# A change to a kernel

A Trainium2 kernel in raw Bass. Each change is traced through the code before it is run; then its result is given, and at the end why.

## The inputs

From the reference program:

~~~python
D_MODEL = 2048
BATCH = 1
SEQ = 256
DEPTH = 1
HEAD_DIM = 64
MIX_WIDTH = D_MODEL
SWA_WIDTH = 3 * MIX_WIDTH // 8
SWA_HEADS = SWA_WIDTH // HEAD_DIM
SWA_KV_HEADS = SWA_HEADS // 3
SWA_GROUP = SWA_HEADS // SWA_KV_HEADS
WINDOW = 128
SWA_BLOCK = 128
REL_BUCKETS = 32
REL_MAX_DIST = 128
GLA_WIDTH = 3 * MIX_WIDTH // 8
GLA_HEADS = 4
GLA_DV = GLA_WIDTH // GLA_HEADS
GLA_DK = GLA_DV // 2
GLA_LOWRANK = 16
GLA_CHUNK = 64
GATE_NORMALIZER = 16.0
GATE_LOG_MIN = -1.0
SB_WIDTH = MIX_WIDTH - SWA_WIDTH - GLA_WIDTH
SB_HEADS = SB_WIDTH // HEAD_DIM
SB_BLOCK = 128
D_FF = 4 * D_MODEL
RMS_EPS = 1e-6
NEG_INF = -1e30
PROJ_SIZES = (
    SWA_WIDTH, SWA_KV_HEADS * HEAD_DIM, SWA_KV_HEADS * HEAD_DIM,
    GLA_HEADS * GLA_DK, GLA_HEADS * GLA_DK, GLA_WIDTH, GLA_WIDTH, GLA_LOWRANK,
    SB_WIDTH, SB_WIDTH, SB_WIDTH,
)
PROJ_WIDTH = sum(PROJ_SIZES)
CTX_LEN = 256
GRID_W = 64
N_MIXERS = 3
MIXER_NA = 0
MIXER_GMLP = 1
MIXER_CONV = 2
NA_HEADS = 16
WIN_H = 8
WIN_W = 16
def setup_inputs(seed=0):
    out = dict(first_inputs(seed))
    for name, value in second_inputs(seed + 1).items():
        if name != "x":
            out[name + "_2"] = value
    return out
def setup_inputs(seed=0):
    import zlib
    import numpy as np
    out = dict(_drawn_inputs(seed))
    spreads = {}
    factors = {'swa_sinks': 4.052,
     'gla_gate_b': 4.154,
     'gla_norm': 3.685,
     'sb_out_norm': 2.789,
     'norm_mix_g_2': 8.0,
     'b_ada_2': 3.089,
     'na_q_g_2': 8.0,
     'na_k_g_2': 8.0,
     'na_rpb_2': 8.0,
     'ffn_conv_b_2': 27.274,
     'norm_ffn_g_2': 5.202}
    for name, (base, spread) in spreads.items():
        noise = np.random.default_rng([zlib.crc32(name.encode()), seed]).standard_normal(out[name].shape)
        drawn = base * np.exp(spread * noise) if base else spread * noise
        out[name] = __import__('jax').numpy.asarray(drawn.astype(out[name].dtype))
    for name, factor in factors.items():
        out[name] = (out[name] * factor).astype(out[name].dtype)
    return out
~~~

## The kernel

This version passes the check below. Parts that the changes do not touch are left out, as marked.

~~~python
import math
from contextlib import ExitStack, contextmanager
import numpy as np
import concourse.bass as bass
from concourse import mybir
F32 = mybir.dt.float32
F32R = mybir.dt.float32r
ACT = mybir.ActivationFunctionType
ALU = mybir.AluOpType
AXX = mybir.AxisListType.X
P = 128
S = 256
RT = S // P
D = 2048
KC = D // P
HD = 64
SWA_W = 768
DK, DV, LR, CH = 96, 192, 16, 64
SB_W = 512
NH, NHD = 16, 128
GRID, WIN_W = 64, 16
FFN = 5504
FC = FFN // P
EPS = 1e-6
# ... lines 25 to 27 left out
ADA_N = 8
CTX_G = 3
# ... lines 30 to 35 left out
RING = 4
U_IN = 0
U_OUT = U_IN + 8 * len(PANELS_IN)
U_MLP = U_OUT + 8 * 4
# ... lines 40 to 51 left out
def shape_constants():
# ... lines 53 to 64 left out
    first = np.clip(qc - WIN_W // 2, 0, GRID - WIN_W)
# ... lines 66 to 77 left out
C_ADAB, C_GATEB, C_CONV = 114, 210, 214
NCOLS = C_CONV + 4 * 2 * FC
NROWS_DMA = len(COLS0) + 2 + 8 + 8
AHEAD = 2
NA_SCALE = float(NHD) ** -0.5
# ... lines 83 to 89 stand in the diff
    def mark(self, ins):
        ins.then_inc(self.sem, 1)
        self.n += 1
    def wait(self, back=0):
        value = self.n - back
        for var, per in self.turns:
            value = var * per + value
        self.eng.wait_ge(self.sem, value)
    def done(self, ins):
        self.mark(ins)
        self.wait()
    @contextmanager
    def loop(self, start, end, per):
        enter = self.n
        self.n = enter - start * per
        at = self.n
        with self.eng.Fori(start, end) as var:
            self.turns.append((var, per))
            yield var
            self.turns.pop()
        assert self.n - at == per, f"{self.n - at} steps in a turn"
        self.n = enter + (end - start) * per
def program(nc, t, out):
    ctx = ExitStack()
    with ctx:
        def sb(name, shape, dt=F32):
            return ctx.enter_context(nc.sbuf_tensor(name, shape, dt))
        def sem(name):
            return ctx.enter_context(nc.semaphore(name))
# ... lines 119 to 121 left out
        ahi = sb("ahi", [P, KC, 2 * S], F32R)
        alo = sb("alo", [P, KC, 2 * S], F32R)
        x = sb("x", [P, RT, D])
        cst = sb("cst", [P, NCONST])
        cols = sb("cols", [P, NCOLS])
        mods = sb("mods", [P, 96])
        modc = sb("modc", [P, 48])
# ... lines 129 to 131 left out
        ps = ctx.enter_context(nc.psum_tensor("ps", [P, 8, 512], F32))
        G = [ps[:, 0:2, :], ps[:, 2:4, :]]
        Gf = [g.rearrange("p a b -> p (a b)") for g in G]
        X = [ps[:, 4 + b, :] for b in range(4)]
# ... lines 136 to 138 left out
        def area(first, *shape):
            n = int(np.prod(shape))
            v = arena[:, first:first + n]
            if len(shape) == 1:
                return v
            names = "abcd"[:len(shape)]
            return v.rearrange(f"p ({' '.join(names)}) -> p {' '.join(names)}",
                               **{names[i]: shape[i] for i in range(len(shape) - 1)})
        ident, ones = C("ident"), C("ones")
# ... lines 148 to 163 left out
        xs = area(0, RT, D)
# ... lines 165 to 171 left out
        nfin = area(11008, D)
        ctxr = area(13056, RT, D)
# ... lines 174 to 186 left out
        gb = area(14976, D)
        gdiag = area(4096, D)
        gdiag2, gb2 = area(9472, D), area(11520, D)
        turned_f = area(8448, 2, 2, S)
        tmp = area(4096, 1024)
        held = area(5120, 1024)
        cvt = area(6144, 1024)
        negsink, sink = stat[:, 0:12], stat[:, 12:24]
        smax, snm, sden, ses = (stat[:, 24 + 24 * i:48 + 24 * i] for i in range(4))
# ... lines 196 to 201 stand in the diff
        nst = sb("nst", [P, 48])
        coefs = sb("coefs", [P, 48])
        bias_dram = nc.dram_tensor("swa_bias_scratch", [12, P, S], F32, kind="Internal").ap()
        tab_dram = nc.dram_tensor("na_table_scratch", [112, GRID, P], F32, kind="Internal").ap()
        eb_dram = nc.dram_tensor("na_bias_scratch", [P, 16 * 384], F32, kind="Internal").ap()
        raw_full = [sem(f"raw_full{i}") for i in range(RING)]
        hi_done, lo_done = sem("hi_done"), sem("lo_done")
        unit_used = sem("unit_used")
        drained = [sem("drained0"), sem("drained1")]
        act_step, dve_step, pool_step = sem("act_step"), sem("dve_step"), sem("pool_step")
        x_in, cst_in, small_in, rows_in = sem("x_in"), sem("cst_in"), sem("small_in"), sem("rows_in")
        colT, cols_ok = sem("colT"), sem("cols_ok")
        a_f = sem("a_f")
        ss_a, rstd_ok, xs_ok, turned, a_hi, a_lo = (sem(n) for n in
                                                    ("ss_a", "rstd_ok", "xs_ok", "turned", "a_hi", "a_lo"))
        ft_mm, ft_ok, ft_out, bm_in, bm_ok = (sem(n) for n in ("ft_mm", "ft_ok", "ft_out", "bm_in", "bm_ok"))
        in_ready = sem("in_ready")
        lr_ok = [sem(f"lr_ok{i}") for i in range(RING)]
        w_s, w_t, w_nm, w_p, w_tr, w_pt, w_o, w_out_ok = (sem("swa_" + n) for n in
            ("scores", "logits", "max", "exp", "turned", "pt", "pv", "out"))
        gla = {n: sem("gla_" + n) for n in ("gate", "l", "b", "eb", "ki", "d", "ke", "turn", "kend", "sc",
                                            "scm", "intra", "ic", "ds", "st", "inter", "add")}
        sbs = {n: sem("sb_" + n) for n in ("z", "l", "p", "c", "arg", "w", "o", "out")}
# ... lines 225 to 230 stand in the diff
        tab_ok, tab_out, e_in, e_out, nf_in, ctx_in = (sem(n) for n in
            ("tab_ok", "tab_out", "e_in", "e_out", "nf_in", "ctx_in"))
        ctx_rs, ctx_ok = sem("ctx_rs"), sem("ctx_ok")
        cond_ok, coef_ok = sem("cond_ok"), sem("coef_ok")
        n_eh, n_s, n_t, n_nm, n_p, n_pn, n_tr, n_pt, n_o, n_oc = (sem("na_" + n) for n in
            ("bias", "scores", "logits", "max", "exp", "probs", "turned", "pt", "pv", "out"))
        n_sq, n_nsum, n_rs, n_norm = (sem("na_" + n) for n in ("sq", "nsum", "rs", "norm"))
        gb_mm, gb_ok, gb_rd = sem("gb_mm"), sem("gb_ok"), sem("gb_rd")
        x_done, stored = sem("x_done"), sem("stored")
        f_a, f_v, f_h = sem("f_a"), sem("f_v"), sem("f_h")
        D0_IN, D1_IN = 10, 6
        D_OUT = (D0_IN + 2, D1_IN + 2)
        D_MLP = (D_OUT[0] + 16, D_OUT[1] + 16)
# ... lines 244 to 266 left out
        def _(sp):
# ... lines 268 to 271 left out
            def wide(u0, j, w, src, kk=2):
                dst = raw[:, j % RING, :].rearrange("p (k n) -> p k n", n=512)[:, 0:kk, 0:w]
# ... lines 274 to 278 left out
            for n, (name, c0, w) in enumerate(PANELS_IN):
                for j in range(8):
                    u = 8 * n + j
                    if name == "BV0":
                        if u >= RING:
                            sp.wait_ge(lo_done, u - RING + 1)
                        dst = raw[:, j % RING, :].rearrange("p (k n) -> p k n", n=512)
# ... lines 286 to 291 left out
            def out_unit(n, j):
                k = 2 * ORDER_OUT[j]
                cs = slice(512 * n, 512 * n + 512) if isinstance(n, int) else bass.ds(n * 512, 512)
                wide(n * 8 + U_OUT, j, 512, w_o[:, k:k + 2, cs])
            for n in range(2):
                for j in range(8):
# ... lines 298 to 301 left out
                    for i in range(4 * (8 * n + j - 7), 4 * (8 * n + j - 6)) if 7 <= 8 * n + j < 15 else ():
                        h, half = i // 2, i % 2
                        first = (7 * h + 1 - half) * GRID * P + GRID - 1
                        src = bass.AP(tab_dram.tensor, first, [[P - 1, GRID], [GRID * P, 6], [1, GRID]])
# ... lines 306 to 320 left out
            with sp.Fori(1, 9) as i:
                for j in range(12):
                    first = (D, 0, 2 * D)[j // 4]
# ... lines 324 to 347 left out
            with sp.Fori(0, 2) as n:
                for j in range(12):
                    kk = 1 if j % 6 == 5 else 2
# ... lines 351 to 357 stand in the diff
        @block.gpsimd
        def _(pool):
            own = Steps(pool, pool_step)
            pool.sem_inc(f_h, AHEAD)
            own.mark(pool.memset(colrow, 0.0))
# ... lines 363 to 366 left out
            pool.dma_start(bias_dram, fT[0:12, :].unsqueeze(1).to_broadcast([12, P, S])).then_inc(ft_out, 16)
            pool.wait_ge(ft_out, 16)
            pool.wait_ge(turned, 8)
# ... lines 370 to 381 left out
            for n in (0, 3, 1, 2):
                pool.wait_ge(turned, 8 + (EARLY if n in (0, 3) else 8))
                cs = slice(512 * n, 512 * n + 512)
# ... lines 385 to 400 left out
            pool.dma_start(nfin, bass.AP(t["norm_final"].tensor, 0, [[0, P], [1, D]])).then_inc(nf_in, 16)
            pool.dma_start(ctxr, t["ctx_2"].rearrange("b (r p) d -> p (b r) d", p=P)).then_inc(ctx_in, 16)
# ... lines 403 to 405 left out
            for e in range(4, 8):
                ada_load(ADA_N - 1, e)
            def turn(e, off):
                n = (3, 4, 5).index(e)
                for at in range(8):
                    pool.wait_ge(a_hi, TURN_AT[e] + 2 * at + 2)
                    pool.wait_ge(a_f, KC * n + 2 * at + 2)
# ... lines 413 to 421 stand in the diff
                    pool.wait_ge(ada_done, i * 8 + (64 + q - 1))
                    pool.dma_start(ada2[:, q % 2, :, :],
# ... lines 424 to 432 left out
            def hidden(pair, n_local, nc_, down):
# ... lines 434 to 437 left out
                dst = (slice(None), bass.ds(n_local * 4, nc_), slice(S, 2 * S))
                rows_ = p_.rearrange("p (c t) -> p c t", t=S)
# ... lines 440 to 451 left out
        def _(act):
# ... lines 453 to 483 left out
            def split(u0, j, w=1024, extra=None):
                s = j % RING
                act.wait_ge(raw_full[s], u0 * 4 + 16 * (j // RING + 1))
                if extra:
                    act.wait_ge(*extra)
                if not (isinstance(u0, int) and u0 + j < RING):
                    act.wait_ge(unit_used, u0 + (j - RING + 1))
                a, b = (v[:, s, :] for v in (whi, raw))
                if w < 1024:
                    a, b = (v.rearrange("p (k n) -> p k n", n=512)[:, 0:2, 0:w] for v in (a, b))
                act.activation(a, b, ACT.Copy).then_inc(hi_done, 1)
            def rms_rows(n, rows, junk):
                own.done(act.activation(junk, rows, ACT.Square, accum_out=ssum[:, 2 * n:2 * n + 1]))
                act.wait_ge(ss_a, ROW_NORMS.index(n) + 1)
                own.done(act.activation(rstd[:, 2 * n:2 * n + 2], ssum[:, 2 * n:2 * n + 2], ACT.Ln, scale=1.0 / D, bias=EPS))
                act.activation(rstd[:, 2 * n:2 * n + 2], rstd[:, 2 * n:2 * n + 2], ACT.Exp, scale=-0.5)\
                    .then_inc(rstd_ok, 1)
                act.wait_ge(rstd_ok, ROW_NORMS.index(n) + 1)
            def turn(e, off, gain, shift=None, order=range(8), at_=range(8)):
                for at in at_:
                    act.wait_ge(turned, 8 * e + at + 1)
                    for c in range(2):
                        k = 2 * order[at] + c
                        z = X[at % 4][:, c * S:c * S + S]
                        b = shift(k) if shift else 0.0
                        act.activation(ahi[:, k, off:off + S], z, ACT.Identity, scale=gain(k), bias=b).then_inc(a_hi, 1)
# ... lines 510 to 566 left out
            def gla_a(n):
# ... lines 568 to 575 left out
                if n == 8:
# ... lines 577 to 579 left out
                    last = g1[0:DK].rearrange("p h (c t) -> p h c t", t=CH)[:, :, :, CH - 1]
# ... lines 581 to 644 left out
            def panel_squares(n):
                act.wait_ge(drained[n % 2], (D0_IN, D1_IN)[n % 2] + n // 2 + 1)
                for r in range(RT):
                    own.done(act.activation(area(3072, 512), x[:, r, 512 * n:512 * n + 512], ACT.Square,
                                            accum_out=psq[:, r, n:n + 1]))
            g_mlp = lambda k: cols[:, 16 + k:17 + k]
            for n in range(4):
                for j in range(4, 12):
                    split(U_OUT, 8 * n + j)
                    if n and j == 9:
                        turn(2, 0, g_mlp, at_=range(2 * n - 2, 2 * n))
                        panel_squares(n - 1)
# ... lines 657 to 663 stand in the diff
                        if j % 8 == 3:
                            q = j // 8 - 1
                            act.wait_ge(unit_used, g * 64 + i * 16 + (U_MLP + 8 * q + 8))
                            act.activation(relu, Gf[q], ACT.Relu).then_inc(drained[q], 1)
                            act.wait_ge(drained[q], g * 4 + i + (D_OUT[q] + 1))
                            act.wait_ge(hid_v, g * 4 + i * 2 + (q + AHEAD))
# ... lines 670 to 694 stand in the diff
                    act.wait_ge(n_nm, a + 1)
                    act.activation(pr[:, m % 2, :], pr[:, m % 2, :], ACT.Exp, bias=nst[:, 4 + m:5 + m],
                                   accum_out=nst[:, 8 + m:9 + m]).then_inc(n_p, 1)
                if 1 <= m <= 4:
# ... lines 699 to 702 left out
                    act.activation(pT[:, T % 2, :], X[2], ACT.Copy).then_inc(n_pt, 1)
            def inv_rms(i, r):
# ... lines 705 to 707 left out
                act.activation(v, X[2], ACT.Ln, scale=1.0 / NHD, bias=EPS).then_inc(n_rs, 1)
                act.wait_ge(n_rs, i * 6 + (2 * r + 1 + AHEAD))
                act.activation(v, v, ACT.Exp, scale=-0.5).then_inc(n_rs, 1)
            def na_turn(i, first):
                u0 = i * 12 + U_NA
                for m in range(12):
                    if not (first and m == 0):
                        split(u0, m + 3)
                    if m == 0 and not first:
                        act.wait_ge(unit_used, u0)
                        act.activation(vv, Gf[1].rearrange("p (c t) -> p c t", t=S), ACT.Copy).then_inc(drained[1], 1)
                    if not first:
                        attend_a(i, m)
                    if m == 4:
# ... lines 722 to 727 stand in the diff
                    if m == 8:
                        act.wait_ge(unit_used, u0 + 8)
                        act.activation(nsq[:, 0:512], X[0], ACT.Square).then_inc(n_sq, 1)
# ... lines 731 to 735 left out
            split(U_WO, 3)
            act.wait_ge(unit_used, U_WO)
            act.activation(vv, Gf[1].rearrange("p (c t) -> p c t", t=S), ACT.Copy).then_inc(drained[1], 1)
# ... lines 739 to 741 left out
            for k in range(KC):
                act.activation(ahi[:, k, S:2 * S], oT[:, k, :], ACT.Copy).then_inc(a_hi, 1)
# ... lines 744 to 750 stand in the diff
            turn(5, 0, lambda k: coefs[:, 32 + k:33 + k], lambda k: mods[:, 48 + k:49 + k])
            act.preload_act_table_set("silu_and_others")
            def conv_a(pair, q, nc_, used):
                act.wait_ge(unit_used, used)
                dst = (held, cvt)[q]
                act.wait_ge(f_h, pair * 3 + AHEAD)
                for c in range(nc_):
                    at = C_CONV + q * FC + c
                    ins = act.activation(dst[:, S * c:S * c + S], Gf[q][:, S * c:S * c + S], ACT.Identity,
                                         scale=cols[:, bass.ds(pair * 4 + (at + 4 * FC), 1)],
                                         bias=cols[:, bass.ds(pair * 4 + at, 1)])
# ... lines 762 to 785 left out
        def _(dve):
# ... lines 787 to 791 left out
            def split(u0, j, w=1024):
                s = j % RING
                dve.wait_ge(hi_done, u0 + (j + 1))
                a, b, c = wlo[:, s, :], raw[:, s, :], f(whi[:, s, :])
                if w < 1024:
                    a, b, c = (v.rearrange("p (k n) -> p k n", n=512)[:, 0:2, 0:w] for v in (a, b, c))
                dve.tensor_tensor(a, b, c, ALU.subtract).then_inc(lo_done, 1)
            def ss_rows(n, rows, junk):
                dve.tensor_tensor_reduce(junk, rows, rows, 1.0, 0.0, ALU.mult, ALU.add,
                                         ssum[:, 2 * n + 1:2 * n + 2]).then_inc(ss_a, 1)
            def scale_rows(n, dst, rows):
                dve.wait_ge(rstd_ok, ROW_NORMS.index(n) + 1)
                dve.tensor_scalar(dst, rows, rstd[:, 2 * n + 1:2 * n + 2], None, ALU.mult).then_inc(xs_ok, 1)
            def turn(e, off, gain, shift=None, order=range(8), at_=range(8)):
                for at in at_:
                    dve.wait_ge(a_hi, TURN_AT[e] + 2 * at + 2)
                    if shift and (at >= 2 or e == 4):
                        dve.wait_ge(a_lo, TURN_AT[e] + 2 * at - 2)
                    for c in range(2):
                        k = 2 * order[at] + c
                        z = X[at % 4][:, c * S:c * S + S]
                        hi = f(ahi[:, k, off:off + S])
                        if shift:
                            dve.tensor_scalar(turned_f[:, at % 2, c, :], z, gain(k), shift(k), ALU.mult, ALU.add)\
                                .then_inc(a_f, 1)
                        else:
                            dve.scalar_tensor_tensor(out=alo[:, k, off:off + S], in0=z, scalar=gain(k), in1=hi,
                                                     op0=ALU.mult, op1=ALU.subtract).then_inc(a_lo, 1)
# ... lines 820 to 932 left out
                    dve.tensor_tensor(m, m, ps[p0:p0 + CH, 4:6, 0:384], ALU.add).then_inc(gd["add"], 1)
# ... lines 934 to 949 left out
            def finish_v(part, n):
# ... lines 951 to 976 left out
                if part == "gate":
                    half = slice(384 * n, 384 * n + 384)
# ... lines 979 to 1008 left out
            def add_panel(n, q, used, done):
                dve.wait_ge(unit_used, used)
                v = x[:, :, 512 * n:512 * n + 512] if isinstance(n, int) else x[:, :, bass.ds(n * 512, 512)]
                dve.tensor_tensor(v, v, G[q], ALU.add).then_inc(done, 1)
            g_mlp = lambda k: cols[:, 16 + k:17 + k]
            for n in range(4):
                for j in range(4, 12):
                    split(U_OUT, 8 * n + j)
                    if n and j == 9:
                        turn(2, 0, g_mlp, at_=range(2 * n - 2, 2 * n))
                dve.wait_ge(x_again, 64)
                add_panel(n, n % 2, U_OUT + 8 * n + 8, drained[n % 2])
            turn(2, 0, g_mlp, at_=range(6, 8))
            dve.wait_ge(psq_ok, 1)
# ... lines 1023 to 1035 stand in the diff
                    return dve.tensor_scalar(acc, piece, sc, None, ALU.mult)
                return dve.scalar_tensor_tensor(out=acc, in0=piece, scalar=sc, in1=acc, op0=ALU.mult, op1=ALU.add)
            def ada_slot(s, ks, cx):
                for k in ks:
# ... lines 1040 to 1043 left out
                    if k:
                        own.wait(1 if cx else 0)
                    own.mark(ada_term(s, k, piece, accL, 0, k == 0))
                    if cx:
                        if k:
                            own.wait(1)
                        own.mark(ada_term(s, k, piece, accC, 16, k == 0))
# ... lines 1051 to 1057 stand in the diff
                    for j in range(4, 20):
                        split(u0, j)
                        slot = 16 * i + j - 4
                        ada_slot(s, [k for k in range(16) if 27 * k // 15 == slot], cx)
                        if j % 8 == 3:
                            q = j // 8 - 1
                            if up:
                                dve.wait_ge(hid_a, g * 4 + (2 * i + q + 1))
                                dve.tensor_tensor(alo[:, 8 * i + 4 * q:8 * i + 4 * q + 4, S:2 * S],
                                                  sqr.rearrange("p (c t) -> p c t", t=S),
# ... lines 1068 to 1110 stand in the diff
                    dve.sem_inc(gb_ok, 1)
                if m == 4:
                    dve.wait_ge(gb_mm, 1)
                    dve.tensor_copy(gb[:, 0:1536].rearrange("p (a b) -> p a b", a=3), ps[:, 5:8, :]).then_inc(gb_rd, 1)
                if m == 8:
                    dve.wait_ge(gb_mm, 2)
                    dve.tensor_copy(gb[:, 1536:D], X[1]).then_inc(gb_rd, 1)
            KG, QG = cols[:, R_KG:R_KG + 1], cols[:, R_QG:R_QG + 1]
# ... lines 1119 to 1150 left out
            def ada_tail(i, slot):
                ks = ([3 * slot + c for c in range(3)] if slot < 4 else [8 + slot] if slot < 8 else
                      [16 + 4 * (slot - 8) + c for c in range(4)])
                for kk in ks:
                    s, k = divmod(kk, 16)
                    q = kk // 4
                    if k % 4 == 0:
                        dve.wait_ge(ada_in[q % 2], i * 64 + (16 * 16 + 16 * (q // 2) + 16))
                    ins = ada_term(s, k, ada2[:, q % 2, k % 4, :], (acc2, acc3[:, :])[s], 0, k == 0)
                    if k % 4 == 3:
                        ins.then_inc(ada_done, 1)
                        dve.wait_ge(ada_done, i * 8 + (64 + q + 1))
                    else:
                        own.done(ins)
            def ada_out(i, s):
                dve.wait_ge(ada_mm, i * 2 + (ADA_N + s + 1))
                dve.tensor_copy(mods[:, bass.ds(i * 6 + (48 + 3 * s), 3)], X[1][:, 4 * s:4 * s + 3]).then_inc(ada_col, 1)
            def na_turn(i, first):
                u0 = i * 12 + U_NA
                for m in range(12):
                    if m == 0 and not first:
                        ada_out(i - 1, 1)
                    if not (first and m == 0):
# ... lines 1174 to 1182 stand in the diff
                        norm(i, 2)
                        ada_out(i, 0)
            na_turn(0, True)
            with own.loop(1, 8, NA_OWN) as i:
                na_turn(i, False)
            ada_out(7, 1)
            split(U_WO, 3)
            dve.wait_ge(ada_col, ADA_N + 16)
            own.done(dve.tensor_tensor(mods[:, 48:96], mods[:, 48:96], cols[:, C_ADAB + 48:C_ADAB + 96], ALU.add))
            dve.scalar_tensor_tensor(out=coefs[:, 32:48], in0=mods[:, 64:80], scalar=1.0, in1=cols[:, 48:64],
                                     op0=ALU.add, op1=ALU.mult).then_inc(coef_ok, 1)
# ... lines 1194 to 1225 left out
            def conv_v(pair, q, nc_, done):
                dst = (held, cvt)[q]
# ... lines 1228 to 1269 left out
        def _(pe):
# ... lines 1271 to 1305 left out
            def turn_rows(e, src, ready, order=range(8), at_=range(8)):
                for w in ready:
                    pe.wait_ge(*w)
                for at in at_:
                    if at >= 4 or e == 4:
                        pe.wait_ge(a_lo, TURN_AT[e] + 2 * (at - 4) + 2)
                    for c in range(2):
                        for r in range(RT):
                            k = 2 * order[at] + c
                            o = X[at % 4][:, c * S + P * r:c * S + P * r + P]
                            ins = pe.transpose(o, src[:, r, P * k:P * k + P], ident)
                    ins.then_inc(turned, 1)
# ... lines 1318 to 1516 left out
            def mlp_turn(g, cx, first=False):
                for i in range(2):
                    for q in range(2):
                        pe.wait_ge(drained[q], g * 4 + (i + D_OUT[q]))
                        for j in range(8):
# ... lines 1522 to 1526 left out
                            if first and i == 0 and q == 0 and j == 0:
                                turn_rows(2, x, [(drained[1], D_OUT[1])], at_=range(6, 8))
                for i in range(2):
                    for q in range(2):
                        pe.wait_ge(drained[q], g * 4 + (i + D_OUT[q] + 2))
                        for j in range(8):
# ... lines 1533 to 1536 left out
                            if i == 1 and q == 1 and j == 7:
                                ada_sums(accL, X[0], (ada_done, g * 16 + 16), 6, cx)
                            unit_rows(g * 64 + (i * 16 + U_MLP + 32), 8 * q + j, q, 2 * j, S)
            mlp_turn(0, accC, True)
            with pe.Fori(1, CTX_G) as g:
# ... lines 1542 to 1549 stand in the diff
                    hh, qb = m // 2, m % 2
                    if m == 0:
                        pe.wait_ge(n_norm, i * 3 + AHEAD)
                    pe.wait_ge(n_t, a + AHEAD)
                    if m == 0:
                        pe.wait_ge(ada_col, i * 2 + ADA_N)
# ... lines 1556 to 1584 left out
            def na_turn(i, first):
                u0 = i * 12 + U_NA
                for m in range(12):
                    part = m // 4
# ... lines 1589 to 1594 stand in the diff
                    if m == 4:
                        pe.wait_ge(n_norm, i * 3 + AHEAD)
# ... lines 1597 to 1602 stand in the diff
                        if part == 0:
                            for c in range(2):
                                cs = slice(P * c, P * c + P)
                                for y, (a, b) in enumerate(terms(wh[:, kk, cs], wl[:, kk, cs], ahi[:, k, :], alo[:, k, :], True)):
                                    ins = pe.matmul(G[0][:, c, :], a, b, start=st and y == 0, stop=sp_ and y == 2)
                        elif part == 1:
                            for c in range(2):
                                cs = slice(P * c, P * c + P)
                                for y, (a, b) in enumerate(terms(wh[:, kk, cs], wl[:, kk, cs], ahi[:, k, 0:S], alo[:, k, 0:S], True)):
                                    ins = pe.matmul(X[0][:, S * c:S * c + S], a, b, start=st and y == 0 and c == 0,
                                                    stop=sp_ and y == 2, skip_group_check=True)
                        else:
                            for r in range(4):
                                rs = slice(P * r, P * r + P)
                                for y, (a, b) in enumerate(terms(wh[:, kk, :], wl[:, kk, :], ahi[:, k, rs], alo[:, k, rs], False)):
# ... lines 1618 to 1624 stand in the diff
                            ins = pe.matmul(X[1 + b], ones, gdiag[:, 512 * b:512 * b + 512], start=True, stop=True)
                        ins.then_inc(gb_mm, 1)
                    if first and m == 5:
                        pe.wait_ge(gb_rd, 1)
                        pe.matmul(X[1], ones, gdiag[:, 1536:D], start=True, stop=True).then_inc(gb_mm, 1)
                    if not first:
# ... lines 1631 to 1633 left out
                    if m == 9:
                        if first:
                            pe.wait_ge(gb_rd, 2)
# ... lines 1637 to 1644 left out
            for m in range(6):
                attend_p(8, m)
                if 1 <= m <= 4:
                    pe.wait_ge(gb_ok, m + 1)
                    pe.wait_ge(gb_rd, m + 1)
                    pe.matmul(X[0], ones, gdiag2[:, 512 * (m - 1):512 * m], start=True, stop=True).then_inc(gb_mm, 1)
            with pe.Fori(0, 2) as i:
                for q in range(2):
                    pe.wait_ge(drained[q], i + D_NA[q])
                    for j in range(8):
# ... lines 1655 to 1661 stand in the diff
                    pe.wait_ge(drained[q], count(q))
                    for j in range(8):
                        unit_columns(u0, 8 * q + j, q, nc_, 2 * j, 0)
            with pe.Fori(0, 2) as g:
                with pe.Fori(0, 4) as n:
                    pair_units(g * 96 + n * 16 + U_FFN, 4, lambda q: g * 6 + n + D_WO[q])
                with pe.Fori(0, 2) as n:
                    for q in range(2):
                        pe.wait_ge(drained[q], g * 6 + n + (D_WO[q] + 4))
# ... lines 1671 to 1703 left out
~~~

## The check

Each version is built for the chip and then run in the instruction-level simulator with its race detector on. The run must end, and the outputs must be finite and agree with the reference within bounds. A version can fail by a data race, a semaphore race, a deadlock, NaN or inf, wrong values, a read of memory that it has not written, or a refusal by the build. The simulator fills memory that was never written with NaN and refuses most reads of bytes that still belong to an earlier tile. The race detector takes semaphore waits and drains, with what follows from them, as order. Queue order serves between TensorE's matmuls and transposes, except in the row-tile case below; on another engine it does not order a compute instruction's write after an earlier compute instruction's read, whatever the distance. It also counts as data races, when nothing orders them, two engines on one PSUM bank and 32-partition quadrant, reads included; two matmuls from different row tiles of one tiling mode into one bank and quadrant; and two Pool instructions in which different Q7 cores both read or both write the same 16 partitions, the cores being counted from each operand's start partition. A wait on an engine's compute instruction covers its earlier compute instructions. Most reads of SBUF or PSUM bytes last written under another tensor's name are refused, padding included.

## Change 1, to the kernel above

~~~diff
--- before.py
+++ after.py
@@ -83,7 +83,9 @@
 NA_OWN = 36
 TURN_AT = [0, KC, 2 * KC, 3 * KC, 4 * KC, 6 * KC]
 OT_AT = 5 * KC
-ROW_NORMS = (0, 2, 3, 4)
+FIRST_TAIL = {3: (0,), 4: (1,), 5: (2,), 6: (3,), 7: (4, 5), 8: (6, 7), 9: (8,), 10: (9,), 11: (10, 11)}
+MIXED = [(src, 2 * i + n) for i in range(4) for src in ("ctx", "x") for n in range(2)]
+ROW_NORMS = (0, 4)
 class Steps:
     def __init__(self, eng, sem):
         self.eng, self.sem, self.n, self.turns = eng, sem, 0, []
@@ -196,6 +198,7 @@
         ssum, rstd = stat[:, 120:132], stat[:, 132:144]
         mss, mrs = stat[:, 144:156], stat[:, 156:168]
         psq, rms2 = sb("psq", [P, RT, 4]), sb("rms2", [P, RT])
+        fsq, fsum, frms = sb("fsq", [P, 4, 4]), sb("fsum", [P, 4]), sb("frms", [P, 3, RT])
         acc3 = sb("acc3", [P, TAIL_W])
         tabp = acc3[:, 0:P]
         dec = sb("dec", [P, 16])
@@ -225,6 +228,9 @@
         mix_a, mix_v = sem("mix_a"), sem("mix_v")
         x_again = sem("x_again")
         psq_ok = sem("psq_ok")
+        x3_ok, y_ok, fsq_ok, fvar_ok, frms_ok, r1_ok, x2_ok = (sem("fin_" + n) for n in
+            ("x3", "y", "sq", "var", "rms", "r1", "x2"))
+        xs_a, xs_v = sem("xs_a"), sem("xs_v")
         hid_a, hid_v = sem("hid_a"), sem("hid_v")
         ada_in = [sem(f"ada_in{i}") for i in range(4)]
         ada_done, ada_mm, ada_col = sem("ada_done"), sem("ada_mm"), sem("ada_col")
@@ -351,7 +357,7 @@
                     k0 = 32 + 2 * (j % 6)
                     wide(n * 12 + U_DOWN, j, 512, fd[:, k0:k0 + kk, bass.ds(n * 1024 + (j // 6) * 512, 512)], kk)
             for n in range(4):
-                sp.wait_ge(x_done, 4 + n)
+                sp.wait_ge(x_done, 2 + n)
                 sp.dma_start(out.rearrange("b (r p) d -> p (b r) d", p=P)[:, :, 512 * n:512 * n + 512],
                              x[:, :, 512 * n:512 * n + 512]).then_inc(stored, 16)
             sp.wait_ge(stored, 64)
@@ -413,9 +419,13 @@
                     k = slice(2 * at, 2 * at + 2)
                     pool.tensor_tensor(alo[:, k, off:off + S], turned_f[:, at % 2],
                                        ahi[:, k, off:off + S].bitcast(F32), ALU.subtract).then_inc(a_lo, 2)
-            turn(3, 0)
-            turn(4, S)
-            pool.wait_ge(turned, 8 * 5)
+            for s, (src, at) in enumerate(MIXED):
+                pool.wait_ge(a_hi, TURN_AT[3] + 2 * s + 2)
+                pool.wait_ge(a_f, 2 * s + 2)
+                k, off = slice(2 * at, 2 * at + 2), S if src == "ctx" else 0
+                pool.tensor_tensor(alo[:, k, off:off + S], turned_f[:, s % 2], ahi[:, k, off:off + S].bitcast(F32),
+                                   ALU.subtract).then_inc(a_lo, 2)
+            pool.wait_ge(x2_ok, 1)
             def attention_loads(i):
                 for q in range(8):
                     s, c = q // 4, q % 4
@@ -657,7 +667,7 @@
             turn(2, 0, g_mlp, at_=range(6, 8))
             panel_squares(3)
             act.sem_inc(psq_ok, 1)
-            with own.loop(0, 4, 4) as g:
+            def mlp_up(g):
                 with own.loop(0, 2, 2) as i:
                     for j in range(4, 20):
                         split(g * 64 + i * 16 + U_MLP, j)
@@ -670,25 +680,76 @@
                             own.done(act.activation(sqr, relu, ACT.Square))
                             act.activation(ahi[:, bass.ds(i * 8 + 4 * q, 4), S:2 * S],
                                            sqr.rearrange("p (c t) -> p c t", t=S), ACT.Copy).then_inc(hid_a, 1)
+            with own.loop(0, 3, 4) as g:
+                mlp_up(g)
                 with act.Fori(0, 2) as i:
                     for j in range(4, 20):
                         split(g * 64 + i * 16 + (U_MLP + 32), j)
-            act.wait_ge(x_done, 1)
-            rms_rows(2, x[:, 0, :], xs[:, 0, :])
             act.wait_ge(ctx_in, 16)
-            act.wait_ge(ada_col, ADA_N)
             for r in range(RT):
-                own.done(act.activation(area(4096, D), ctxr[:, r, :], ACT.Square, accum_out=ssum[:, 10 + r:11 + r]))
+                for half in range(2):
+                    own.done(act.activation(area(3072, 1024), ctxr[:, r, 1024 * half:1024 * half + 1024], ACT.Square,
+                                            accum_out=fsq[:, r, half:half + 1]))
+            act.sem_inc(ctx_rs, 1)
+            act.wait_ge(ctx_rs, 2)
             own.done(act.activation(rstd[:, 10:12], ssum[:, 10:12], ACT.Ln, scale=1.0 / D, bias=EPS))
             act.activation(rstd[:, 10:12], rstd[:, 10:12], ACT.Exp, scale=-0.5).then_inc(ctx_rs, 1)
-            act.wait_ge(x_done, 2)
-            rms_rows(3, x[:, 0, :], xs[:, 0, :])
-            act.activation(xs[:, 0, :], x[:, 0, :], ACT.Copy, scale=rstd[:, 6:7]).then_inc(xs_ok, 1)
-            act.wait_ge(ctx_rs, 1)
+            act.wait_ge(ctx_rs, 3)
             act.activation(ctxr[:, 0, :], ctxr[:, 0, :], ACT.Copy, scale=rstd[:, 10:11]).then_inc(ctx_ok, 1)
+            mlp_up(3)
+            junk_a = X[3]
+            def final_squares(n):
+                cs = slice(512 * n, 512 * n + 512)
+                act.wait_ge(drained[n % 2], D_MLP[n % 2] - 1 + n // 2)
+                for r in range(RT):
+                    own.done(act.activation(junk_a, x[:, r, cs], ACT.Square, accum_out=fsq[:, r, n:n + 1]))
+                act.wait_ge(y_ok, n + 1)
+                for r in range(RT):
+                    own.done(act.activation(junk_a, xs[:, r, cs], ACT.Square, accum_out=fsq[:, 2 + r, n:n + 1]))
+            for j in range(4, 36):
+                split(U_MLP + 3 * 64 + 32, j)
+                if j % 8 == 5 and j > 8:
+                    final_squares(j // 8 - 1)
+            cs3 = slice(1536, D)
+            for r in range(RT):
+                act.wait_ge(x3_ok, r + 1)
+                own.done(act.activation(junk_a, x[:, r, cs3], ACT.Square, accum_out=fsq[:, r, 3:4]))
+            act.wait_ge(y_ok, 4)
+            own.done(act.activation(junk_a, xs[:, 0, cs3], ACT.Square, accum_out=fsq[:, 2, 3:4]))
+            act.sem_inc(fsq_ok, 1)
+            def mixed_step(s):
+                src, at = MIXED[s]
+                act.wait_ge(turned, 8 * 3 + s + 1)
+                for c in range(2):
+                    k = 2 * at + c
+                    z = X[s % 4][:, c * S:c * S + S]
+                    if src == "ctx":
+                        act.activation(ahi[:, k, S:2 * S], z, ACT.Identity, scale=coefs[:, 16 + k:17 + k],
+                                       bias=modc[:, k:k + 1]).then_inc(a_hi, 1)
+                    else:
+                        act.activation(ahi[:, k, 0:S], z, ACT.Identity, scale=coefs[:, k:k + 1],
+                                       bias=mods[:, k:k + 1]).then_inc(a_hi, 1)
+            def scale_piece(c, dst, src, by):
+                cs = slice(512 * c, 512 * c + 512)
+                act.activation(dst[:, 0, cs], src[:, 0, cs], ACT.Copy, scale=by).then_inc(xs_a, 1)
             act.wait_ge(coef_ok, 2)
-            turn(3, 0, lambda k: coefs[:, k:k + 1], lambda k: mods[:, k:k + 1])
-            turn(4, S, lambda k: coefs[:, 16 + k:17 + k], lambda k: modc[:, k:k + 1])
+            mixed_step(0)
+            act.wait_ge(fvar_ok, 1)
+            own.done(act.activation(frms[:, 1, :], frms[:, 0, :], ACT.Ln))
+            act.activation(frms[:, 1, :], frms[:, 1, :], ACT.Exp, scale=-0.5).then_inc(frms_ok, 1)
+            act.wait_ge(frms_ok, 1)
+            scale_piece(0, xs, xs, frms[:, 1, 0:1])
+            mixed_step(1)
+            for c in range(1, 4):
+                scale_piece(c, xs, xs, frms[:, 1, 0:1])
+                mixed_step(4 * c - 2)
+                mixed_step(4 * c - 1)
+                mixed_step(4 * c)
+                mixed_step(4 * c + 1)
+            own.done(act.activation(frms[:, 2, :], fsum[:, 0:2], ACT.Ln, scale=1.0 / D, bias=EPS))
+            act.activation(frms[:, 2, :], frms[:, 2, :], ACT.Exp, scale=-0.5).then_inc(r1_ok, 1)
+            mixed_step(14)
+            mixed_step(15)
             def attend_a(i, m):
                 if m < 4:
                     a = i * 4 + (m - 4)
@@ -722,6 +783,8 @@
                         act.wait_ge(unit_used, u0 + 4)
                         act.activation(nsq, Gf[0], ACT.Square).then_inc(n_sq, 1)
                     if m == 6:
+                        if first:
+                            act.wait_ge(x2_ok, 1)
                         inv_rms(i, 0)
                     if m == 7:
                         inv_rms(i, 1)
@@ -744,7 +807,7 @@
             with act.Fori(0, 4) as n:
                 for j in range(4, 12):
                     split(n * 8 + U_WO, j)
-            act.wait_ge(x_done, 3)
+            act.wait_ge(x_done, 1)
             rms_rows(4, x[:, 0, :], xs[:, 0, :])
             act.activation(xs[:, 0, :], x[:, 0, :], ACT.Copy, scale=rstd[:, 8:9]).then_inc(xs_ok, 1)
             act.wait_ge(coef_ok, 3)
@@ -1023,13 +1086,19 @@
             own.done(dve.tensor_reduce(rms2[:, :], psq[:, :, :], AXX, ALU.add))
             own.done(dve.tensor_scalar(rms2[:, :], rms2[:, :], 1.0 / D, EPS, ALU.mult, ALU.add))
             own.done(dve.reciprocal(rms2[:, :], rms2[:, :]))
-            def add_scaled(n, q, used, done):
+            def add_scaled(n, q, used, done, by_row=False):
                 dve.wait_ge(unit_used, used)
                 for r in range(RT):
                     v = x[:, r, 512 * n:512 * n + 512]
                     ins = dve.scalar_tensor_tensor(out=v, in0=G[q][:, r, :], scalar=rms2[:, r:r + 1], in1=v,
                                                    op0=ALU.mult, op1=ALU.add)
-                ins.then_inc(done, 1)
+                    if by_row:
+                        ins.then_inc(x3_ok, 1)
+                if by_row:
+                    dve.wait_ge(x3_ok, 2)
+                    dve.sem_inc(done, 1)
+                else:
+                    ins.then_inc(done, 1)
             def ada_term(s, k, piece, acc, c, first):
                 sc = cond[:, c + k:c + k + 1]
                 if first:
@@ -1051,7 +1120,7 @@
                     if k % 2 == 1:
                         own.wait()
                         dve.sem_inc(ada_done, 1)
-            def mlp_half(g, up, cx):
+            def mlp_half(g, up, cx, last=False):
                 s = g * 2 + (0 if up else 1)
                 for i in range(2):
                     u0 = g * 64 + (16 * i + (U_MLP if up else U_MLP + 32))
@@ -1068,43 +1137,89 @@
                                                   f(ahi[:, 8 * i + 4 * q:8 * i + 4 * q + 4, S:2 * S]), ALU.subtract)\
                                     .then_inc(hid_v, 1)
                             else:
-                                add_scaled(i * 2 + q, q, u0 + (8 * q + 8), drained[q])
+                                if last and i + q == 2:
+                                    ada_out_wide(s, cx)
+                                add_scaled(i * 2 + q, q, u0 + (8 * q + 8), drained[q], last and i + q == 2)
+                                if last and i + q < 2:
+                                    final_product(i * 2 + q)
+                if not last:
+                    ada_out_wide(s, cx)
+            def ada_out_wide(s, cx):
                 dve.wait_ge(ada_mm, s + 1)
                 if cx:
                     own.mark(dve.tensor_copy(modc[:, bass.ds(s * 6, 6)], X[0][:, 8:14]))
                 dve.tensor_copy(mods[:, bass.ds(s * 6, 6)], X[0][:, 0:6]).then_inc(ada_col, 1)
+            def final_product(n):
+                cs = slice(512 * n, 512 * n + 512)
+                dve.wait_ge(drained[n % 2], D_MLP[n % 2] - 1 + n // 2)
+                dve.tensor_tensor(xs[:, :, cs], x[:, :, cs], nfin[:, cs].unsqueeze(1).to_broadcast([P, RT, 512]), ALU.mult)\
+                    .then_inc(y_ok, 1)
             with own.loop(0, CTX_G, 2 * 33) as g:
                 mlp_half(g, True, True)
                 mlp_half(g, False, True)
-            with own.loop(CTX_G, 4, 2 * 16) as g:
-                mlp_half(g, True, False)
-                mlp_half(g, False, False)
-            for q in range(2):
-                dve.wait_ge(drained[q], D_MLP[q])
-            dve.sem_inc(x_done, 1)
-            ss_rows(2, x[:, 1, :], xs[:, 1, :])
-            dve.wait_ge(rstd_ok, ROW_NORMS.index(2) + 1)
-            dve.wait_ge(nf_in, 16)
-            for r in range(RT):
-                own.mark(dve.scalar_tensor_tensor(out=x[:, r, :], in0=x[:, r, :], scalar=rstd[:, 4 + r:5 + r], in1=nfin,
-                                                  op0=ALU.mult, op1=ALU.mult))
-            own.wait()
-            dve.sem_inc(x_done, 1)
-            ss_rows(3, x[:, 1, :], xs[:, 1, :])
-            dve.wait_ge(ada_col, ADA_N)
-            own.mark(dve.tensor_tensor(mods[:, 0:48], mods[:, 0:48], cols[:, C_ADAB:C_ADAB + 48], ALU.add))
+            own.mark(dve.tensor_tensor(mods[:, 0:32], mods[:, 0:32], cols[:, C_ADAB:C_ADAB + 32], ALU.add))
             own.done(dve.tensor_tensor(modc[:, 0:32], modc[:, 0:32], cols[:, C_ADAB:C_ADAB + 32], ALU.add))
             for v, o in ((mods, 0), (modc, 16)):
                 dve.scalar_tensor_tensor(out=coefs[:, o:o + 16], in0=v[:, 16:32], scalar=1.0, in1=cols[:, 32:48],
                                          op0=ALU.add, op1=ALU.mult).then_inc(coef_ok, 1)
-            scale_rows(3, xs[:, 1, :], x[:, 1, :])
             dve.wait_ge(ctx_rs, 1)
+            dve.tensor_reduce(ssum[:, 10:12], fsq[:, 0:2, 0:2], AXX, ALU.add).then_inc(ctx_rs, 1)
+            mlp_half(3, True, False)
+            dve.wait_ge(ctx_rs, 3)
             dve.tensor_scalar(ctxr[:, 1, :], ctxr[:, 1, :], rstd[:, 11:12], None, ALU.mult).then_inc(ctx_ok, 1)
+            dve.wait_ge(nf_in, 16)
+            mlp_half(3, False, False, True)
+            cs3 = slice(1536, D)
+            for r in range(RT):
+                ins = dve.tensor_tensor(xs[:, r, cs3], x[:, r, cs3], nfin[:, cs3], ALU.mult)
+                if r == 0:
+                    ins.then_inc(y_ok, 1)
+                else:
+                    own.done(ins)
+            own.done(dve.tensor_tensor_reduce(X[2], xs[:, 1, cs3], xs[:, 1, cs3], 1.0, 0.0, ALU.mult, ALU.add, fsq[:, 3, 3:4]))
+            dve.wait_ge(fsq_ok, 1)
+            own.done(dve.tensor_reduce(fsum[:, :], fsq[:, :, :], AXX, ALU.add))
+            own.done(dve.tensor_scalar(frms[:, 0, :], fsum[:, 0:2], EPS / D, EPS * EPS, ALU.mult, ALU.add))
+            dve.scalar_tensor_tensor(out=frms[:, 0, :], in0=fsum[:, 2:4], scalar=1.0 / D, in1=frms[:, 0, :],
+                                     op0=ALU.mult, op1=ALU.add).then_inc(fvar_ok, 1)
+            def mixed_step(s):
+                src, at = MIXED[s]
+                dve.wait_ge(turned, 8 * 3 + s + 1)
+                if s >= 2:
+                    dve.wait_ge(a_lo, TURN_AT[3] + 2 * s - 2)
+                for c in range(2):
+                    k = 2 * at + c
+                    z = X[s % 4][:, c * S:c * S + S]
+                    if src == "ctx":
+                        dve.tensor_scalar(turned_f[:, s % 2, c, :], z, coefs[:, 16 + k:17 + k], modc[:, k:k + 1],
+                                          ALU.mult, ALU.add).then_inc(a_f, 1)
+                    else:
+                        dve.tensor_scalar(turned_f[:, s % 2, c, :], z, coefs[:, k:k + 1], mods[:, k:k + 1],
+                                          ALU.mult, ALU.add).then_inc(a_f, 1)
+            def scale_piece(c, dst, src, by):
+                cs = slice(512 * c, 512 * c + 512)
+                dve.tensor_scalar(dst[:, 1, cs], src[:, 1, cs], by, None, ALU.mult).then_inc(xs_v, 1)
             dve.wait_ge(coef_ok, 2)
-            turn(3, 0, lambda k: coefs[:, k:k + 1], lambda k: mods[:, k:k + 1])
-            turn(4, S, lambda k: coefs[:, 16 + k:17 + k], lambda k: modc[:, k:k + 1])
+            mixed_step(0)
+            dve.wait_ge(frms_ok, 1)
+            scale_piece(0, xs, xs, frms[:, 1, 1:2])
+            mixed_step(1)
+            for c in range(1, 4):
+                scale_piece(c, xs, xs, frms[:, 1, 1:2])
+                for s in range(4 * c - 2, 4 * c + 2):
+                    mixed_step(s)
+            mixed_step(14)
+            mixed_step(15)
+            def residual_rows():
+                dve.wait_ge(r1_ok, 1)
+                for r in range(RT):
+                    own.mark(dve.scalar_tensor_tensor(out=x[:, r, :], in0=x[:, r, :], scalar=frms[:, 2, r:r + 1], in1=nfin,
+                                                      op0=ALU.mult, op1=ALU.mult))
+                own.wait()
+                dve.sem_inc(x2_ok, 1)
             def spread_early(m):
                 if m == 0:
+                    own.done(dve.tensor_tensor(mods[:, 32:48], mods[:, 32:48], cols[:, C_ADAB + 32:C_ADAB + 48], ALU.add))
                     for c in range(KC):
                         own.mark(dve.tensor_scalar(gdiag[:, P * c:P * c + P], ident, mods[:, 32 + c:33 + c], None, ALU.mult))
                     own.wait()
@@ -1174,9 +1289,13 @@
                         split(u0, m + 3)
                     if first:
                         spread_early(m)
+                        if m == 2:
+                            residual_rows()
+                        for slot in FIRST_TAIL.get(m, ()):
+                            ada_tail(i, slot)
                     else:
                         attend_v(i, m)
-                    ada_tail(i, m)
+                        ada_tail(i, m)
                     if m in (6, 7):
                         norm(i, m - 6)
                     if m == 10:
@@ -1542,8 +1661,24 @@
                 mlp_turn(g, accC)
             with pe.Fori(CTX_G, 4) as g:
                 mlp_turn(g, None)
-            turn_rows(3, xs, [(xs_ok, 4), (ada_col, ADA_N)])
-            turn_rows(4, ctxr, [(ctx_ok, 2)])
+            def mixed_rows(steps):
+                for s in steps:
+                    src, at = MIXED[s]
+                    if s == 0:
+                        pe.wait_ge(ctx_ok, 2)
+                        pe.wait_ge(ada_col, ADA_N)
+                    if s >= 4:
+                        pe.wait_ge(a_lo, TURN_AT[3] + 2 * (s - 4) + 2)
+                    if src == "x":
+                        pe.wait_ge(xs_a, at // 2 + 1)
+                        pe.wait_ge(xs_v, at // 2 + 1)
+                    rows_ = ctxr if src == "ctx" else xs
+                    for c in range(2):
+                        for r in range(RT):
+                            k = 2 * at + c
+                            o = X[s % 4][:, c * S + P * r:c * S + P * r + P]
+                            ins = pe.transpose(o, rows_[:, r, P * k:P * k + P], ident)
+                    ins.then_inc(turned, 1)
             def attend_p(i, m):
                 if m < 4:
                     a = i * 4 + (m - 4)
@@ -1589,6 +1724,7 @@
                     j = m % 4
                     wh, wl = (v[:, m % RING, :].rearrange("p (k n) -> p k n", n=256) for v in (whi, wlo))
                     if m == 0 and first:
+                        mixed_rows(range(8))
                         pe.wait_ge(drained[0], D_MLP[0])
                     elif m == 0:
                         pe.wait_ge(n_norm, i * 3 + (AHEAD - 1))
@@ -1597,6 +1733,8 @@
                     if m == 8:
                         pe.wait_ge(drained[1], i + D_MLP[1])
                     pe.wait_ge(lo_done, u0 + (m + 1))
+                    if first and m < 4:
+                        pe.wait_ge(a_lo, TURN_AT[3] + 8 * (m + 1))
                     for kk in range(4):
                         k = 4 * j + kk
                         st, sp_ = k == 0, k == KC - 1
@@ -1618,7 +1756,9 @@
                                     ins = pe.matmul(Gf[1][:, S * r:S * r + S], a, b, start=st and y == 0 and r % 2 == 0,
                                                     stop=sp_ and y == 2, skip_group_check=True)
                     ins.then_inc(unit_used, 1)
-                    if first and m == 0:
+                    if first and m < 2:
+                        mixed_rows(range(8 + 4 * m, 12 + 4 * m))
+                    if first and m == 3:
                         pe.wait_ge(gb_ok, 1)
                         pe.wait_ge(a_lo, OT_AT)
                         for b in range(3):
@@ -1655,7 +1795,7 @@
                         if q == 0:
                             pe.wait_ge(a_lo, OT_AT + 2 * j + 2)
                         unit_rows(i * 16 + U_WO, 8 * q + j, q, 2 * j, S)
-            turn_rows(5, xs, [(xs_ok, 6), (gb_rd, 6)])
+            turn_rows(5, xs, [(xs_ok, 4), (gb_rd, 6)])
             pe.wait_ge(a_lo, 7 * KC)
             def pair_units(u0, nc_, count):
                 for q in range(2):
~~~

### Trace

1. Diff in order.
- Constants: `FIRST_TAIL`, `MIXED` (16 steps, alternating ctx and x pairs), `ROW_NORMS` cut to `(0, 4)`.
- SBUF: `fsq`, `fsum`, `frms` (28 words in all). Semaphores: `x3_ok` to `x2_ok`, `xs_a`, `xs_v`.
- SP: `x_done` threshold 4+n becomes 2+n.
- Pool: one mixed loop writes `alo`; the loads then wait on `x2_ok`.
- ACT: `mlp_up`, ctx squares moved before group 3, junk at `area(3072, 1024)` and X[3] (bank 7), `mixed_step`, `scale_piece`.
- ACT: an `x2_ok` wait at m 6, and `x_done` 3 becomes 1.
- DVE: `add_scaled` by row, `ada_out_wide`, `final_product`, mods/modc/coefs moved ahead of group 3, fused norm, `residual_rows`, tail slots moved.
- PE: `mixed_rows` inside `na_turn(0)`, `a_lo` waits, gdiag matmul at m 3, `xs_ok` 6 becomes 4.

2. Counters. The old x_done had two `dve.sem_inc(x_done, 1)` that are gone, so 3 to 1 and 4+n to 2+n agree. Two `rms_rows` with their ss_a and rstd_ok increments left, so `ROW_NORMS.index(4)` falls from 3 to 1 in step. xs_ok lost two, and `turn_rows(5, ...)` asks 4. Consistent.

3. MIXED order: s=0,1 are ctx 0,1; s=2,3 are x 0,1; s=4,5 ctx 2,3; s=6,7 x 2,3. TURN_AT[3] is 48 and each Pool step adds 2 to a_lo. Before s=2, DVE waits a_lo 50, which is step 0 done, so turned_f slot 0 is free. PE before s=4 waits 50, again step 0. At s=15 DVE waits 76, step 13. The first matmul unit m=0 waits `TURN_AT[3] + 8 * (m + 1)` = 56, four steps, covering k 0..3 of both halves; m=3 waits 80, all sixteen. These agree.

4. Can PE and the vector engines wait on each other? PE issues steps 0..7 at m=0, 8..11 after m=0, 12..15 after m=1. Units m=0..3 need lo_done u0+1..u0+4, which the mlp splits (j up to 19) already give. DVE reaches na_turn only after step 15, which needs only m=0 and m=1. The tail loads wait on x2_ok, posted at DVE m=2; `ada_tail` starts at m=3. No cycle.

5. The last mlp group. ACT j=13, 21, 29 gives final_squares 0, 1, 2. Its wait for n=0 is drained[0] >= 28-1 = 27: 12 at D_OUT, 12 for three groups, 2 for the up half, 1 for panel 0, so 27. DVE posts that at its j=11, needing only units already split by ACT. n=2 needs 28. On DVE `i + q == 2` holds only for i=q=1, so `ada_out_wide(7)` precedes the last panel once. PE's sum into X[0] comes before its last unit and wants ada_done 64, reached by slot 27. No cycle.

6. PSUM junk. ACT writes X[3], bank 7, with `own.done` each time; DVE writes X[2], bank 6. PE's next write there is s=2 and s=3, behind `xs_a` and `xs_v` >= 1, both posted after those junk writes and covering them. X[0] at s=0 follows `ada_col` 8, posted by the last reader. No shared bank.

7. Fused norm algebra: 1/sqrt(my + eps*mx + eps^2) equals r1 times the second rstd; `EPS / D` and `EPS * EPS` give it. DVE waits `fsq_ok` before reducing and before scaling xs row 1, so ACT's reads of that row are over. Values hold.

8. Scratch. xs is arena 0..4095, so `area(3072, 1024)` is half of xs row 1; ACT's ctx squares end before ctx_rs 3, which DVE waits for before `final_product`. Where relu, sqr and accL lie is in left-out lines, so this overlap stays undecided.

9. The moved modulation block. After `own.loop(0, CTX_G, 2 * 33)` the code goes straight to:
`own.mark(dve.tensor_tensor(mods[:, 0:32], mods[:, 0:32], cols[...], ALU.add))`
Previously `dve.wait_ge(ada_col, ADA_N)` stood in front of it. That wait left with the removed block. Who wrote mods 0..31 last?
`dve.tensor_copy(mods[:, bass.ds(s * 6, 6)], X[0][:, 0:6]).then_inc(ada_col, 1)`
For g=0, s=0,1 write 0..11. For g=1, 12..23. For g=2, s=4 writes 24..29 and s=5 writes 30..35. The s=5 copy is the last DVE instruction of the loop's last turn, and it writes columns 30 and 31 that the add reads and rewrites.

10. Is anything between them? `mlp_half(2, False, True)` ends in `ada_out_wide`: wait ada_mm 6, copy to modc (marked on own), copy to mods (counted on ada_col). Leaving `loop` runs only `self.turns.pop()`, an assert and a Python assignment; no own.wait is printed. The add on mods carries `own.mark`, which does not wait, and the modc add follows at once. Its 0..31 also reads modc 30, 31 from the s=5 modc copy, whose own count is first waited for in the `own.done` after that very add. So both pairs, copy then add, have no semaphore wait between them.

11. Does DVE queue order save it? The Trainium skill's Vector engine page says the pipeline drain does not make a same-engine read-after-write safe, and measured stale reads without a semaphore. The checker takes only waits and drains as order here. The `Fori` exit is a loop branch by what is shown; a hidden drain there is the one thing that would close it, and none is printed. The rest of the kernel guards dependent DVE pairs with `own.done`.

12. Could the same gap hit mods 32..47? The add is in `spread_early(0)`, after `own.done` waits on later DVE instructions, which cover the s=6 and s=7 copies. That one closes. The coefs ops follow `own.done` of both adds, and `mixed_step` waits coef_ok 2. PE's `turned` reads of ctxr wait ctx_ok 2. `residual_rows` waits r1_ok, and own.wait precedes x2_ok. gb over ctxr is written at m=4, after turned 40. No further fault found.

13. Weighing: the counters, the deadlock paths, the PSUM banks and the arithmetic close. The unordered pair in step 9 is present on every schedule, since it is two adjacent dependent instructions on one queue with the only guarding wait removed. It is met before group 3, ahead of everything else new on DVE. The forecast is a data race on mods/modc columns 30..31.

Verdict before the run: it fails with a data race (chance of passing: 14 in 100).

### Result

The version failed with a data race.

~~~text
RaceCondition: Single-core race (core 0)
READ(mods) without proper synchronization with prior op WRITE(mods) which is DVE instruction #825, but this READ is only synchronized with DVE instructions through #817.
Prior Instruction I-5466 : DVE TensorCopy out=[dt.float32@mods_set:R[DVE_tmp_5467][[96, 128], [1, 6]]] in=[dt.float32@ps_set+2048:[[4096, 128], [1, 6]]]  update:S[ada_col]++1
Current Instruction I-5471 : DVE TensorTensor out=[dt.float32@mods_set:[[96, 128], [1, 32]]] in=[dt.float32@mods_set:[[96, 128], [1, 32]], dt.float32@cols_set+114:[[558, 128], [1, 32]]] op=AluOpType.add  update:S[dve_step]++1
  Fil
~~~

## Trying a fix

Steps 9 and 10 found it: #825, updating `ada_col`, is the s=5 `mods` copy; I-5471 is the 0:32 add, ordered only through #817; the tail is cut. The repair needs `ada_col` 6. DVE `mixed_step` likewise lost its `a_hi` wait, so ACT and DVE read one PSUM bank unordered.

~~~diff
--- before.py
+++ after.py
@@ -1158,4 +1158,5 @@
                 mlp_half(g, True, True)
                 mlp_half(g, False, True)
+            dve.wait_ge(ada_col, 2 * CTX_G)
             own.mark(dve.tensor_tensor(mods[:, 0:32], mods[:, 0:32], cols[:, C_ADAB:C_ADAB + 32], ALU.add))
             own.done(dve.tensor_tensor(modc[:, 0:32], modc[:, 0:32], cols[:, C_ADAB:C_ADAB + 32], ALU.add))
@@ -1185,5 +1186,5 @@
             def mixed_step(s):
                 src, at = MIXED[s]
-                dve.wait_ge(turned, 8 * 3 + s + 1)
+                dve.wait_ge(a_hi, TURN_AT[3] + 2 * s + 2)
                 if s >= 2:
                     dve.wait_ge(a_lo, TURN_AT[3] + 2 * s - 2)
~~~

Two copies in each of three groups make six `ada_col` increments; the wait also covers the earlier `modc` copy, and increment seven follows it on DVE. Waiting for `a_hi` 48 + 2s + 2 puts the DVE read after both ACT reads of step s. ACT's step s needs nothing from DVE's step s, so no cycle appears. The risk left is scratch overlap in unprinted lines, such as `relu` or `accL` inside `xs`. Chance of passing: 77 in 100.

The patched version passed the check.

The run confirms that with both hunks the check passes; the patched version was not run on a chip. It cures the `mods` fault. The `a_hi` hunk restores the order of the old `turn`, but no run tested it alone, so its need rests on reading the code. It gives up ACT and DVE reading one step's bank at once; the early ctx work, mixed steps and fused norm stay.

## Why change 1 failed

The check's own text decides it: waits and drains give order, and DVE queue order does not serve. Before the change, `dve.wait_ge(ada_col, ADA_N)` stood ahead of the additions and protected them. The `own.wait()` after the two products with `nfin` also did so, since a wait on a DVE compute instruction covers the earlier compute ones. The move left both waits behind.

The Trainium skill's Vector engine page reports stale same-engine reads measured without a semaphore, so the hazard is real. There the read hit the freshly written tail at once; here the overlap comes 30 elements into the read, after a loop branch. Whether a chip would return stale values here is not run.

The trace in hindsight. The forecast was right; steps 9 to 11 decided it, and the result settles step 11's doubt: no drain at the loop exit closes the pair.

Step 1 is false: "28 words in all". 16 + 4 + 6 is 26.

Step 6's "No shared bank" holds for the junk banks alone. Step 12's "No further fault found" and step 13's claim that "the PSUM banks" close are false by the code. ACT and DVE `mixed_step` both waited on `turned, 8 * 3 + s + 1` and then read the same `X[s % 4]`, an unordered pair that the check counts as a race. No run reported this pair; the patched version orders it. Step 13's "the only guarding wait removed" is false too, since the old `own.wait()` also covered the copies.

Step 8 was left open on unseen lines; the patched version passes with that overlap as it was. Step 12's closing of mods 32..47 holds, and the patched version passes without a further wait there.

To carry over. When a block moves ahead of a loop or group that used to precede it, list each wait that no longer stands before it and check the last write, same-engine ones included, to every column it reads. When a helper is rewritten for two engines, compare its waits with the old one's, since both may now read one PSUM bank.
